# A change to a kernel

A Trainium2 kernel in raw Bass. Each change is traced through the code before it is run; then its result is given, and at the end why.

## The inputs

From the reference program:

~~~python
D_MODEL = 1024
BATCH = 1
SEQ = 256
DEPTH = 1
N_MIXERS = 2
MLSTM_HEADS = 4
MLSTM_DK = 128
MLSTM_DV = D_MODEL // MLSTM_HEADS
MLSTM_CHUNK = 128
QK_WIDTH = MLSTM_HEADS * MLSTM_DK
V_WIDTH = MLSTM_HEADS * MLSTM_DV
N_GATE_COLS = 4 * MLSTM_HEADS
MLSTM_IN_WIDTH = 2 * QK_WIDTH + 2 * V_WIDTH + N_GATE_COLS
FORGET_BIAS = 3.0
POOL_WINDOWS = (2, 4, 8, 16)
POOL_GROUPS = len(POOL_WINDOWS)
POOL_GROUP_WIDTH = D_MODEL // POOL_GROUPS
D_FF = 4 * D_MODEL
PLE_DIM = 256
N_MLSTM_LAYERS = (DEPTH + N_MIXERS - 1) // N_MIXERS
N_POOL_LAYERS = DEPTH // N_MIXERS
EPS = 1e-6
CHUNK = 64
Q_BLOCK = 128
FOX_HEADS = 8
FOX_HEAD_DIM = 64
FOX_WIDTH = FOX_HEADS * FOX_HEAD_DIM
RWKV_HEADS = 8
RWKV_HEAD_DIM = 64
RWKV_WIDTH = RWKV_HEADS * RWKV_HEAD_DIM
W_LORA = 64
A_LORA = 64
G_LORA = 128
GN_EPS = 64e-5
PEER_HEADS = 8
PEER_N_KEYS = 128
PEER_N_EXPERTS = PEER_N_KEYS * PEER_N_KEYS
PEER_HALF = 128
PEER_TOPK = 16
PEER_TOKEN_BLOCK = 128
DN_ALPHA = (2 * DEPTH) ** 0.25
LN_EPS = 1e-5
def setup_inputs(seed=0):
    out = dict(first_inputs(seed))
    for name, value in second_inputs(seed + 1).items():
        if name != "x":
            out[name + "_2"] = value
    return out
def setup_inputs(seed=0):
    import zlib
    import numpy as np
    out = dict(_drawn_inputs(seed))
    spreads = {}
    factors = {'norm_ple': 5.877,
     'ple_gate_b': 26.945,
     'fox_f_bias_2': 38.144,
     'rwkv_w2_2': 8.0,
     'rwkv_k_k_2': 37.732,
     'rwkv_k_a_2': 3.901,
     'rwkv_ln_g_2': 4.872,
     'rwkv_ln_b_2': 33.527,
     'ln1_b_2': 3.963,
     'ln2_b_2': 5.682}
    for name, (base, spread) in spreads.items():
        noise = np.random.default_rng([zlib.crc32(name.encode()), seed]).standard_normal(out[name].shape)
        drawn = base * np.exp(spread * noise) if base else spread * noise
        out[name] = __import__('jax').numpy.asarray(drawn.astype(out[name].dtype))
    for name, factor in factors.items():
        out[name] = (out[name] * factor).astype(out[name].dtype)
    return out
~~~

## The kernel

This version passes the check below. Parts that the changes do not touch are left out, as marked.

~~~python
from contextlib import ExitStack
import concourse.bass as bass
from concourse import mybir
ALU = mybir.AluOpType
ACT = mybir.ActivationFunctionType
F32 = mybir.dt.float32
F32R = mybir.dt.float32r
BF16 = mybir.dt.bfloat16
U32 = mybir.dt.uint32
AX_X = mybir.AxisListType.X
P = 128
S = 256
# ... lines 13 to 27 left out
NEG = -1.0e30
BLK = 16
PH, NK, TOPK = 8, 128, 16
LISTS = 2 * PH
IJG_AT = NK // 8 - 2
COUNTS = [
    ("qk", 8), ("v", 8), ("o", 8), ("mix_out", 8), ("w1", 32), ("w2", 32), ("ple_gate", 8), ("ple", 2),
    ("rwkv", RW_CHUNKS), ("fox_qk", 8), ("fox_v", 4), ("gates", 16), ("p_fox", 4), ("p_rwkv", 4), ("w_o", 8),
    ("peer_q", 16), ("keys", 2), ("u", NK), ("v_table", NK),
# ... lines 37 to 69 left out
def bass_blocks(nc, weights, x_in, p_in, vec_in, rows_in, gate_w_in, lora_in, mb_in, fb_in, out, rest_dram, x2_dram):
    with ExitStack() as ctx:
        base = 16512
        slab = ctx.enter_context(nc.sbuf_tensor("slab", [P, 53208], F32))
        def at(name, shape, dt, offset):
            return nc.alloc_sbuf_tensor_at(name, shape, dt, offset=base + offset)
# ... lines 76 to 79 left out
        WH = at("WH", [P, RING, D], F32R, 40960)
        WL = at("WL", [P, RING, D], F32R, 57344)
        C0 = 73728
        iota_f = at("iota_f", [P, P], F32, C0)
        ST = at("ST", [P, P], F32, C0 + 512)
        ident = at("ident", [P, P], F32, C0 + 1024)
        vec = at("vec", [P, N_VEC], F32, C0 + 1536)
# ... lines 87 to 93 stand in the diff
        A0 = 81664
        M0 = A0 + 114688
        mask_m = at("mask_m", [P, 2, 2, S], F32, M0)
        fpt = at("fpt", [P, 2, 384], F32, M0)
        mask_f = at("mask_f", [P, S], F32, M0 + 4096)
        mask_r = at("mask_r", [P, P], F32, M0 + 5120)
        blk_ones = at("blk_ones", [P, P], F32, M0 + 5632)
# ... lines 101 to 143 left out
        fr = at("fr", [FH, 3, S], F32, C0 + 4160)
# ... lines 145 to 163 left out
        GL = at("GL", [P, NPAIR, NCH], F32, C0 + 7328)
# ... lines 165 to 177 left out
        HS = at("HS", [P, NK, S], F32, A0)
# ... lines 179 to 181 left out
        SC = at("SC", [P, NT, LISTS, NK], F32, R0 + 32768)
# ... lines 183 to 187 left out
        bv = at("bv", [P, NT, PH, TOPK], F32, R0 + 9216)
        be = at("be", [P, NT, PH, TOPK], F32, R0 + 10240)
        bp = at("bp", [P, PH, TOPK], U32, R0 + 3584)
        bai = at("bai", [P, PH, TOPK], U32, R0 + 4096)
        bbi = at("bbi", [P, PH, TOPK], U32, R0 + 4608)
        baf = at("baf", [P, PH, TOPK], F32, R0 + 5120)
# ... lines 194 to 202 stand in the diff
        LB2 = at("LB2", [P, D], F32, 20480)
        PS = ctx.enter_context(nc.psum_tensor("PS", [P, 8, 512], F32))
        iota_ps = PS[:, 3, S:S + P]
        sems = {}
        def sem(name):
            if name not in sems:
                sems[name] = ctx.enter_context(nc.semaphore(name))
            return sems[name]
# ... lines 211 to 216 left out
            return PS[:, bank:bank + 2, :].rearrange("p b (a s) -> p (b a) s", a=2)
        def chunked(x):
            return x.rearrange("p c (n t) -> p (c n) t", t=CH_T)
        def part(x, k):
            return x[:, :, :, k, :].rearrange("p q c t -> p (q c) t")
        def score_bank(h):
# ... lines 223 to 228 stand in the diff
            sp.dma_start(H[:, :, :], x_in.rearrange("(t p) d -> p t d", p=P)).then_inc(sem("x_landed"), 16)
            for n in range(RING):
                sp.dma_start(RAW[:, n, :], weights[n]).then_inc(w_landed[n], 16)
            full = (N_ITEMS // RING) * RING
            with sp.Fori(1, N_ITEMS // RING) as i:
                for slot in range(RING):
                    n = i * RING
                    sp.wait_ge(w_lo, n + (slot + 1 - RING))
                    sp.dma_start(RAW[:, slot, :], weights[bass.ds(n + slot, 1)].rearrange("a p d -> p (a d)")).then_inc(w_landed[slot], 16)
# ... lines 238 to 245 left out
        def _(pool):
            made = sem("pool_made")
            count = [0]
            def link(ins):
                count[0] += 1
                ins.then_inc(made, 1)
                pool.wait_ge(made, count[0])
# ... lines 253 to 256 left out
            keep(ident[:, :], [[-1, P]], 0, 1, ALU.is_equal)
            nc.gpsimd.memset(ones_row[:, :], 1.0).then_inc(sem("ident_ready"), 1)
            link(nc.gpsimd.memset(sel4[:, :, :], 1.0))
            keep(sel4[:, :, :], [[-1, MH], [0, P]], 0, 1, ALU.is_equal)
            link(nc.gpsimd.memset(sel8[:, :, :], 1.0))
            keep(sel8[:, :, :], [[-1, FH], [0, P]], 0, 1, ALU.is_equal)
# ... lines 263 to 290 left out
            def split_low(n, slot):
                pool.wait_ge(w_hi, n + 1)
                nc.gpsimd.tensor_tensor(WL[:, slot, :], RAW[:, slot, :], plain(WH[:, slot, :]),
                                        ALU.subtract).then_inc(w_lo, 1)
# ... lines 295 to 301 left out
        def _(act):
            A = nc.scalar.activation
            feed_at = [0]
            def split_high(n, slot, used=None):
                act.wait_ge(w_landed[slot], landed_value(n))
                if used is not None:
                    act.wait_ge(w_used, used)
                nc.scalar.copy(WH[:, slot, :], RAW[:, slot, :]).then_inc(w_hi, 1)
# ... lines 310 to 325 left out
            act.dma_start(nfin[:, :], rows_in[0:1, :].broadcast_to([P, D])).then_inc(sem("params_landed"), 16)
            def root(src, dst, msem):
                act.wait_ge(sem("ms_ready"), msem)
                A(dst, src, ACT.Sqrt).then_inc(sem("sq_ready"), 1)
            def sumsq(r, name, value):
                for g in range(2):
                    act.wait_ge(sem(name), value if name == "x_landed" else value + g)
                    for t in range(NT):
                        k = slice(g * 512, (g + 1) * 512)
# ... lines 335 to 337 left out
            def evac_high(r, gain, chunks=range(KC)):
                for c in chunks:
                    act.wait_ge(sem("tr_ready"), 4 * r + c // 2 + 1)
                    src = PS[:, 4 + c // 2, (c % 2) * S:(c % 2 + 1) * S]
                    A(XH[:, c, :], src, ACT.Copy, scale=col(gain, c) if gain else 1.0).then_inc(sem("xh_ready"), 1)
# ... lines 343 to 346 left out
            nc.scalar.copy(FWH[:, :, :], gw[:, :, 16:24]).then_inc(sem("gwh_ready"), 1)
# ... lines 348 to 352 left out
            A(GA[:, 2:4, :], f2, ACT.Abs).then_inc(sem("g_act"), 1)
            act.wait_ge(sem("g_act"), 1)
            A(GA[:, 2:4, :], GA[:, 2:4, :], ACT.Exp, scale=-1.0).then_inc(sem("g_act"), 1)
            act.wait_ge(sem("g_act"), 2)
            act.wait_ge(sem("consts_ready"), 1)
            A(GA[:, 2:4, :], GA[:, 2:4, :], ACT.Ln, bias=eps_c[0:MH, 0:1]).then_inc(sem("g_act"), 1)
            feed(FIRST["qk"] + 4)
            act.wait_ge(sem("m_ready"), 1)
            A(GA[:, 0:2, :], GA[:, 0:2, :], ACT.Exp, scale=-1.0).then_inc(sem("emt_ready"), 1)
# ... lines 362 to 371 left out
            for e in range(2 * MH):
# ... lines 373 to 381 left out
                A(WE[:, e % 2], WE[:, e % 2], ACT.Exp, scale=-1.0).then_inc(sem("e_ready"), 1)
# ... lines 383 to 410 left out
            def z_high(m):
                act.wait_ge(sem("zf_ready"), m + 1)
                nc.scalar.copy(ZH[:, m, :], ZF[:, m % 4, :]).then_inc(sem("zh_ready"), 1)
            for m in range(32):
# ... lines 415 to 417 left out
                A(RT[:, m % 4, :], PS[:, 4 + m % 4, 0:S], ACT.Relu).then_inc(sem("relu_ready"), 1)
# ... lines 419 to 426 left out
            nc.scalar.copy(PTH[:, :, :], PS[:, 0, :].rearrange("p (c s) -> p c s", c=2)).then_inc(sem("pth_ready"), 1)
# ... lines 428 to 437 left out
            def times_mu(m):
# ... lines 439 to 443 left out
                A(Z[:, m % 4, 1:S + 1], PS[:, 4 + m % 3, 0:S], ACT.Copy, scale=col("mu", m)).then_inc(sem("z_ready"), 1)
            def kk_squared(c):
                act.wait_ge(sem("sh_ready"), K_AT + c + 1)
                A(kk2[:, c, :], SH[:, K_AT + c, :], ACT.Square, scale=col("k_k", c)).then_inc(sem("kksq_ready"), 1)
            for m in range(RW_CHUNKS):
# ... lines 449 to 453 left out
                if m == 2:
                    act.wait_ge(sem("sh_ready"), 2)
                    A(LT[:, 1, :], SH[:, LORA_AT + 1, :], ACT.Sigmoid).then_inc(sem("lt_ready"), 1)
# ... lines 457 to 474 left out
                if m == 8:
                    act.wait_ge(sem("cum_ready"), 1)
                    A(four(0), cum[:, :, :], ACT.Exp, scale=DECAY).then_inc(sem("growth_ready"), 1)
                if m == 11:
                    act.wait_ge(sem("keys_ready"), 2)
                    A(four(2), cum[:, :, :], ACT.Exp, scale=-DECAY).then_inc(sem("growth_ready"), 1)
# ... lines 481 to 485 left out
            def by_token(n):
                act.wait_ge(sem("tok_mm"), n + 1)
                dst = UV[:, n] if n < NCH else BKT[:, n - NCH]
                nc.scalar.copy(dst.rearrange("p q n -> p (q n)"), PS[:, 7, :]).then_inc(sem("tok_ready"), 1)
            for m in range(8):
                used(FIRST["fox_qk"] + m)
                nc.scalar.copy(fqk[:, m, :], PS[:, 4 + (RW_CHUNKS + m) % 3, 0:S]).then_inc(sem("fqk_out"), 1)
# ... lines 493 to 504 left out
            nc.scalar.copy(GG[:, :, :].rearrange("p c s -> p (c s)"), PS[:, 0:2, :].rearrange("p b n -> p (b n)")).then_inc(
# ... lines 506 to 508 left out
            A(fr[:, 1, :], fr[:, 0, :], ACT.Abs).then_inc(sem("f_act"), 1)
            act.wait_ge(sem("f_act"), 1)
            A(fr[:, 1, :], fr[:, 1, :], ACT.Exp, scale=-1.0).then_inc(sem("f_act"), 1)
            act.wait_ge(sem("f_act"), 2)
            A(fr[:, 1, :], fr[:, 1, :], ACT.Ln, bias=eps_c[0:FH, 0:1]).then_inc(sem("f_act"), 1)
# ... lines 514 to 519 left out
            def f_exp(h):
# ... lines 521 to 523 left out
                A(PS[:, b, 0:P], fp[:, h % 2, 0:P], ACT.Exp, bias=ST[:, s0 + 2:s0 + 3], scale=FD ** -0.5,
                  accum_out=ST[:, s0 + 4:s0 + 5])
                A(PS[:, b, P:384], fp[:, h % 2, P:384], ACT.Exp, bias=ST[:, s0 + 3:s0 + 4], scale=FD ** -0.5,
                  accum_out=ST[:, s0 + 5:s0 + 6]).then_inc(sem("fexp_ready"), 1)
            def f_pt(h):
# ... lines 529 to 531 left out
                nc.scalar.copy(fpt[:, h % 2, :], PS[:, 4, 0:384]).then_inc(sem("fpt_ready"), 1)
            for k, (_, _, dst, adds, _) in enumerate(INVERSE):
# ... lines 534 to 540 left out
                for half in range(2):
                    act.wait_ge(sem(f"inv_mm{half}"), k + 1)
                    units = slice(UNITS * half, UNITS * half + UNITS)
                    nc.scalar.copy(inv[dst][0:64, units, :].rearrange("p u n -> p (u n)"),
                                   PS[0:64, 2 * half, :]).then_inc(sem(f"inv_low{half}"), 1)
            gate_out(1)
            def yf_high(half):
                act.wait_ge(sem("fo_mm"), 4 * half + 4)
                nc.scalar.copy(YFH[:, 2 * half:2 * half + 2, :].rearrange("p c s -> p (c s)"), PS[:, 5, :]).then_inc(
                    sem("yfh_ready"), 1)
            for h in range(FH):
# ... lines 552 to 555 left out
                if h % 2:
                    act.wait_ge(sem("y_mm"), c + 1)
                    nc.scalar.copy(YT[:, :, c * CH_T:(c + 1) * CH_T],
                                   PS[:, 1, 0:S].rearrange("p (q t) -> p q t", q=NPAIR)).then_inc(sem("yt_ready"), 1)
                f_pt(h)
                if h % 2 == 0:
                    act.wait_ge(sem("u_mm"), c + 1)
                    for h2 in range(2):
                        rows = slice(64 * h2, 64 * h2 + 64)
                        last = nc.scalar.copy(UV[rows, c, :, rows],
# ... lines 566 to 573 left out
            for b in range(2):
                act.wait_ge(sem("yc_ready"), b + 1)
                A(T[0][:, 2 * b:2 * b + 2, :], YC[:, 2 * b:2 * b + 2, :], ACT.Square).then_inc(sem("ysq_ready"), 1)
            feed(FIRST["p_fox"] + 1)
            for b in range(2):
                act.wait_ge(sem("gn_mm"), 3 + b)
                A(PS[:, 2 + b, :], PS[:, 2 + b, :], ACT.Ln, bias=eps_c[:, 1:2], scale=1.0 / RN).then_inc(
                    sem("gn_act"), 1)
            act.wait_ge(sem("gn_act"), 2)
            for b in range(2):
                A(PS[:, 2 + b, :], PS[:, 2 + b, :], ACT.Exp, scale=-0.5).then_inc(sem("rstd_ready"), 1)
            feed(FIRST["p_fox"] + 2)
            for b in range(2):
                act.wait_ge(sem("yr_ready"), b + 1)
                nc.scalar.copy(YRH[:, 2 * b:2 * b + 2, :].rearrange("p c s -> p (c s)"), PS[:, 2 + b, :]).then_inc(
# ... lines 589 to 591 left out
            act.dma_start(LG1[:, :], rows_in[2:3, :].broadcast_to([P, D])).then_inc(sem("ln1_landed"), 16)
            act.dma_start(LB1[:, :], rows_in[3:4, :].broadcast_to([P, D])).then_inc(sem("ln1_landed"), 16)
            evac_high(T_MERGED, None)
            feed(FIRST["w_o"] + 7)
            def layer_norm(k, ms_val):
                act.wait_ge(sem("mean_ready"), k + 1)
                for t in range(NT):
                    last = A(LNS[:, t, :], H[:, t, :], ACT.Square, bias=ST[:, 88 + 2 * k + t:89 + 2 * k + t],
# ... lines 600 to 606 left out
            for m in range(LISTS):
                used(FIRST["peer_q"] + m)
                nc.scalar.copy(QH[:, m, :], PS[:, 4 + m % 4, 0:S]).then_inc(sem("qh_ready"), 1)
            used(FIRST["keys"] + 1)
            for t in range(NT):
                nc.scalar.copy(SC[:, t, :, :].rearrange("p l k -> p (l k)"),
                               PS[:, 4 * t:4 * t + 4, :].rearrange("p b n -> p (b n)")).then_inc(sem("u_bank_free"), 1)
            act.wait_ge(sem("u_bank_free"), NT)
            nc.scalar.copy(iota_ps, iota_f[:, :]).then_inc(sem("iota_placed"), 1)
            U0 = FIRST["u"]
            feed(U0)
            assert feed_at[0] == U0 + RING
            def u_evac(i, half):
                act.wait_ge(w_used, U0 + 4 * i + 2 * half + 2)
                A(HS[:, bass.ds(4 * i + 2 * half, 2), :], PS[:, half, :].rearrange("p (j s) -> p j s", j=2),
                  ACT.Gelu).then_inc(sem("u_bank_free"), 1)
            def park(i, b):
                act.wait_ge(sem("gated"), 4 * i + (2 * b + 2))
# ... lines 625 to 634 stand in the diff
                        park(i - NK // 8, 0)
                    elif parks:
                        park(i - (NK // 8 + 1), 1)
            def split_high_dyn(first, rel, c):
                slot = (first + c) % RING
                act.wait_ge(w_landed[slot], 16 * ((first + c) // RING + 1) + 4 * (rel - c))
                act.wait_ge(w_used, rel + (first + 1 - RING))
                nc.scalar.copy(WH[:, slot, :], RAW[:, slot, :]).then_inc(w_hi, 1)
            with act.Fori(0, IJG_AT - 2) as i:
                u_body(i)
            act.wait_ge(sem("bv_ready"), 1)
            A(be[:, :, :, :], be[:, :, :, :], ACT.Exp).then_inc(sem("bexp_ready"), 1)
            with act.Fori(IJG_AT - 2, IJG_AT) as i:
                u_body(i)
            act.wait_ge(sem("ijg_ready"), 1)
# ... lines 650 to 661 stand in the diff
            act.wait_ge(w_used, FIRST["v_table"])
            act.dma_start(LG2[:, :], rows_in[4:5, :].broadcast_to([P, D])).then_inc(sem("ln2_landed"), 16)
            act.dma_start(LB2[:, :], rows_in[5:6, :].broadcast_to([P, D])).then_inc(sem("ln2_landed"), 16)
            V0 = FIRST["v_table"]
            def c_high(j, slot, first=False):
                if not first:
                    act.wait_ge(w_used, j + (V0 + 1 - RING))
                nc.scalar.copy(CH[:, slot, :], HS[:, j, :] if isinstance(j, int) else HS[:, bass.ds(j, 1), :].rearrange(
                    "p a s -> p (a s)")).then_inc(sem("ch_ready"), 1)
            def fetch(block_, b):
                src = rest_dram[block_] if isinstance(block_, int) else \
                    rest_dram[bass.ds(block_, 1)].rearrange("a p n -> p (a n)")
                act.dma_start(stage[:, b, :, :].rearrange("p j a -> p (j a)"), src).then_inc(sem(f"fetched{b}"), 16)
            act.wait_ge(sem("gated"), S // 4)
            for c in range(RING):
                c_high(c, c, True)
            for b in range(2):
                act.wait_ge(sem(f"parked{b}"), 16 * (S // 16))
            for b in range(2):
                fetch(b, b)
            with act.Fori(0, NK // 8 - 1) as i:
# ... lines 683 to 688 left out
            for c in range(4):
                split_high_dyn(V0, NK // 2 + c, c)
            act.wait_ge(sem("rest_gated"), S // 8)
            act.dma_start(H[:, :, :].rearrange("p t d -> p (t d)"), x2_dram).then_inc(sem("x2_back"), 16)
            for c in range(4):
                c_high(NK // 2 + c, c)
            with act.Fori(NK // 8, NK // 4 - 1) as i:
# ... lines 696 to 700 left out
        def _(pe):
            mm = nc.tensor.matmul
            tp = nc.tensor.transpose
            def transposes(r, src, name, value, scale=None, chunks=range(KC)):
                pe.wait_ge(sem(name), value)
                for c in chunks:
                    for t in range(NT):
                        dst = PS[:, 4 + c // 2, (c % 2) * S + t * P:(c % 2) * S + (t + 1) * P]
                        part = src[:, t, c * P:(c + 1) * P]
                        if scale is None:
                            last = tp(dst, part, ident[:, :])
                        else:
                            last = mm(dst, part, scale[:, t, :], start=True, stop=True)
# ... lines 714 to 717 left out
            def split(pairs, dst, start, stop):
                for k, (a, b) in enumerate(pairs):
                    last = mm(dst, a, b, start=start and k == 0, stop=stop and k == len(pairs) - 1)
                return last
            def form_a(first, groups, per_group, xh, xl, bank=lambda g: 2 * (g % 2), free=None, seed=None, ready=None):
                n = first
# ... lines 724 to 742 left out
            def form_b(first, count, place, free, ready=None):
                for m in range(count):
                    n = first + m
# ... lines 746 to 983 left out
            def inverse_step(k, half):
# ... lines 985 to 992 left out
                for u in range(UNITS):
                    unit = UNITS * half + u
                    for h2 in range(2):
                        rows = slice(64 * h2, 64 * h2 + 64)
                        right = eye[rows, :] if b == "I" else inv[b][rows, unit, :]
                        last = mm(PS[rows, 2 * half + h2, u * CH_T:(u + 1) * CH_T], inv[a][rows, unit, :], right,
# ... lines 999 to 1009 left out
            def state_in(c):
                wait("s_ready", c)
                for q in range(NPAIR):
                    for h2 in range(2):
                        rows = slice(64 * h2, 64 * h2 + 64)
                        dst = PS[rows, 0, q * 64:(q + 1) * 64]
                        if c:
                            mm(dst, CR[:, q, c, 0, :], S2[:, q, rows], start=True, stop=True)
                        last = mm(dst, PK[:, c, h2, q, 0:64], UV[:, c, q, rows], start=(c == 0), stop=True,
                                  skip_group_check=True)
                last.then_inc(sem("z_mm"), 1)
            def solve(c):
                wait("zs_ready", c + 1)
                wait("yt_ready", c)
                for q in range(NPAIR):
                    for h2 in range(2):
                        rows = slice(64 * h2, 64 * h2 + 64)
                        last = mm(PS[rows, h2, S + q * 64:S + (q + 1) * 64], MINV[rows, c * NPAIR + q, :],
                                  ZS[rows, q, :], start=True, stop=True)
                last.then_inc(sem("u_mm"), 1)
            def state_out(c):
                wait("u_ready", c + 1)
                if c < NCH - 1:
                    for q in range(NPAIR):
                        last = mm(PS[:, 2, q * P:(q + 1) * P], BKT[:, c, q, :], UV[:, c, q, :], start=True, stop=True)
                    last.then_inc(sem("su_mm"), 1)
                for q in range(NPAIR):
                    if c:
                        mm(PS[:, 1, q * 64:(q + 1) * 64], S2[:, q, :], CR[:, q, c, 1, :], start=True, stop=True)
                    for h2 in range(2):
                        rows = slice(64 * h2, 64 * h2 + 64)
                        last = mm(PS[rows, 1, q * 64:(q + 1) * 64], UV[:, c, q, rows], PK[:, c, h2, q, 64:128],
# ... lines 1042 to 1072 left out
            for b in range(2):
                mm(PS[:, b, :], blk_ones[:, :], YT[:, 2 * b:2 * b + 2, :], start=True, stop=True).then_inc(
# ... lines 1075 to 1077 left out
            for b in range(2):
                wait("ysq_ready", b + 1)
                mm(PS[:, 2 + b, :], blk_ones[:, :], T[0][:, 2 * b:2 * b + 2, :], start=True, stop=True).then_inc(
# ... lines 1081 to 1092 left out
            for i in range(2):
                n = FIRST["keys"] + i
                pe.wait_ge(w_lo, n + 1)
                for j in range(LISTS // 2):
                    l = i * (LISTS // 2) + j
                    wh, wl = WH[:, n % RING, j * NK:(j + 1) * NK], WL[:, n % RING, j * NK:(j + 1) * NK]
                    for t in range(NT):
                        h, lo = QH[:, l, t * P:(t + 1) * P], QL[:, l, t * P:(t + 1) * P]
                        last = split([(h, wh), (h, wl), (lo, wh)], PS[:, 4 * t + l // 4, (l % 4) * NK:(l % 4 + 1) * NK],
                                     True, True)
                last.then_inc(w_used, 1)
# ... lines 1104 to 1116 stand in the diff
                    slot = (U0 + c) % RING
                    if c % 2 == 0:
                        pe.wait_ge(sem("u_bank_free"), 2 * i + (c // 2 + 1))
                    pe.wait_ge(w_lo, 4 * i + (U0 + c + 1))
                    for k in range(KC):
                        wh, wl = WH[:, slot, k * P:(k + 1) * P], WL[:, slot, k * P:(k + 1) * P]
                        last = split([(wh, XH[:, k, :]), (wh, XL[:, k, :]), (wl, XH[:, k, :])],
                                     PS[:, c // 2, (c % 2) * S:(c % 2 + 1) * S], k == 0, k == KC - 1)
                    last.then_inc(w_used, 1)
                    if gates:
                        gates_of(i - NK // 8, c, first)
# ... lines 1128 to 1136 left out
            with pe.Fori(IJG_AT, NK // 8) as i:
                u_body(i)
            u_body(NK // 8, gates=True, first=True)
            with pe.Fori(NK // 8 + 1, NK // 4) as i:
# ... lines 1141 to 1155 left out
            with pe.Fori(1, NK // 4 - 1) as i:
                for c in range(4):
                    v_item(4 * i + c, c)
            for c in range(4):
                v_item(NK - 4 + c, c, stop=(c == 3))
        @block.vector
        def _(dve):
            V = nc.vector
            step = sem("dve_step")
            steps = [0]
            def link(ins):
                steps[0] += 1
                ins.then_inc(step, 1)
                dve.wait_ge(step, steps[0])
# ... lines 1170 to 1174 left out
            def mean_eps(dst, src, scale, eps):
                V.tensor_scalar(dst, src, scale, eps, ALU.mult, ALU.add).then_inc(sem("ms_ready"), 1)
            def root_mean(r):
                rs = ST[:, 16 + 2 * r:18 + 2 * r]
                wait("ss_ready", 2 * r + 1)
                link(V.tensor_scalar(rs, ST[:, 2 * r:2 * r + 2], 1.0 / D, EPS, ALU.mult, ALU.add))
                wait("ss_ready", 2 * r + 2)
                V.scalar_tensor_tensor(rs, ST[:, 8 + 2 * r:10 + 2 * r], 1.0 / D, rs, ALU.mult, ALU.add).then_inc(
                    sem("ms_ready"), 1)
                wait("sq_ready", r + 1 if r == 0 else r + 4)
                link(V.reciprocal(rs, rs))
# ... lines 1186 to 1191 left out
            def low_half(r, gain, chunks=range(KC)):
                for c in chunks:
                    wait("xh_ready", 8 * r + c // 2 * 2 + 2)
                    V.scalar_tensor_tensor(XL[:, c, :], PS[:, 4 + c // 2, (c % 2) * S:(c % 2 + 1) * S],
                                           col(gain, c) if gain else 1.0, plain(XH[:, c, :]), ALU.mult,
                                           ALU.subtract).then_inc(sem("xl_ready"), 1)
# ... lines 1198 to 1201 left out
            V.tensor_tensor(FWL[:, :, :], gw[:, :, 16:24], plain(FWH[:, :, :]), ALU.subtract)
            V.tensor_tensor(GWL[:, :, :], gw[:, :, :], plain(GWH[:, :, :]), ALU.subtract).then_inc(sem("gwl_ready"), 1)
# ... lines 1204 to 1206 left out
            V.tensor_scalar(ST[:, 48:48 + RW_CHUNKS], vec[:, mu:mu + RW_CHUNKS], -1.0, 1.0, ALU.mult, ALU.add)
            link(V.tensor_scalar(ST[:, 100:104], vec[:, ka:ka + 4], -1.0, 1.0, ALU.mult, ALU.add))
            wait("consts_ready", 1)
            link(V.scalar_tensor_tensor(neg_diag[:, :], mask_r[:, 0:CH_T], -1.0, blk16[:, :], ALU.mult, ALU.mult))
            V.scalar_tensor_tensor(neg_off[:, :], mask_r[:, 0:CH_T], -1.0, neg_diag[:, :], ALU.mult, ALU.subtract)
            for h2 in range(2):
                rows = slice(64 * h2, 64 * h2 + 64)
# ... lines 1214 to 1239 left out
            V.tensor_tensor(GA[:, 0:2, :], GA[:, 2:4, :], GA[:, 6:8, :], ALU.add).then_inc(sem("m_ready"), 1)
# ... lines 1241 to 1317 left out
            def add_to_h(first, per_group, alpha=None, half=None, bank=lambda g: 2 * (g % 2)):
                for g in range(2):
                    used(first + per_group * (g + 1) - 1)
                    for t in range(NT):
# ... lines 1322 to 1325 left out
                        else:
                            sums = ST[:, 80 + 2 * g + t:81 + 2 * g + t]
                            last = V.scalar_tensor_tensor(H[:, t, k], H[:, t, k], alpha, src, ALU.mult, ALU.add,
                                                          accum_out=sums)
                    last.then_inc(sem("h_sum" if half is None else half), 1)
# ... lines 1331 to 1333 left out
            def z_low(m):
                wait("zh_ready", m + 1)
                V.tensor_tensor(ZL[:, m, :], ZF[:, m % 4, :], plain(ZH[:, m, :]), ALU.subtract).then_inc(
# ... lines 1337 to 1349 left out
            V.tensor_tensor(PTL[:, :, :], PS[:, 0, :].rearrange("p (c s) -> p c s", c=2), plain(PTH[:, :, :]),
                            ALU.subtract).then_inc(sem("ptl_ready"), 1)
# ... lines 1352 to 1373 left out
            def shift(m):
                wait("z_ready", m + 1)
                V.scalar_tensor_tensor(SH[:, m, :], PS[:, 4 + m % 3, 0:S], ST[:, 48 + m:49 + m], Z[:, m % 4, 0:S],
                                       ALU.mult, ALU.add).then_inc(sem("sh_ready"), 1)
# ... lines 1378 to 1393 left out
            V.tensor_tensor_scan(flat(cum[:, :, :]), resets[:, :], PS[:, 0:2, :].rearrange("p b n -> p (b n)"), 0.0,
                                 ALU.mult, ALU.add).then_inc(sem("cum_ready"), 1)
# ... lines 1396 to 1399 left out
            V.reciprocal(rn8[:, :], rn8[:, :]).then_inc(sem("rn_ready"), 1)
# ... lines 1401 to 1427 left out
            def masked_rwkv(n):
# ... lines 1429 to 1433 left out
                made = PS[:, 3, :].rearrange("p (q n) -> p q n", n=P)
# ... lines 1435 to 1440 left out
            def inverse_inputs(half):
                wait("inv_parts", 8 * half + 8)
                units = slice(UNITS * half, UNITS * half + UNITS)
                V.tensor_tensor(MINV[:, units, :], inv["P0"][:, units, :],
                                eye[:, :].unsqueeze(1).broadcast_to([P, UNITS, CH_T]), ALU.add).then_inc(sem("inv_in"), 1)
# ... lines 1446 to 1460 left out
            V.tensor_scalar(fr[:, 0, :], PS[0:FH, 7, 0:S], fbias[:, 0:1], None, ALU.add).then_inc(sem("fr_ready"), 1)
# ... lines 1462 to 1469 left out
            def f_max(h):
# ... lines 1471 to 1476 left out
                link(V.tensor_tensor_reduce(out=fp[:, h % 2, P:384], in0=PS[:, b, P:384], in1=mask_f[:, :],
                                            scale=1.0, scalar=3.0 * NEG, op0=ALU.add, op1=ALU.max,
# ... lines 1479 to 1489 left out
            for k, (_, _, dst, adds, _) in enumerate(INVERSE):
                for half in range(2):
                    wait(f"inv_mm{half}", k + 1)
                    units = slice(UNITS * half, UNITS * half + UNITS)
                    if adds:
                        wait(f"inv_added{half}", evacuated(k - 1, True))
                        for h2 in range(2):
                            rows = slice(64 * h2, 64 * h2 + 64)
                            X = MINV[rows, units, :].rearrange("p u n -> p (u n)")
# ... lines 1499 to 1507 left out
            def yf_low(half):
                wait("yfh_ready", half + 1)
                V.tensor_tensor(flat(YFL[:, 2 * half:2 * half + 2, :]), PS[:, 5, :],
                                flat(plain(YFH[:, 2 * half:2 * half + 2, :])), ALU.subtract).then_inc(sem("yfl_ready"), 1)
            def next_state(c):
                wait("su_mm", c + 1)
                sums = PS[:, 2, :].rearrange("p (q n) -> p q n", n=P)
# ... lines 1515 to 1536 left out
            for b in range(2):
                wait("gn_mm", b + 1)
                V.scalar_tensor_tensor(two(YC, b), PS[:, b, :], -1.0 / RN, two(YT, b), ALU.mult,
                                       ALU.add).then_inc(sem("yc_ready"), 1)
# ... lines 1541 to 1544 left out
            for b in range(2):
# ... lines 1546 to 1548 left out
                for c in (2 * b, 2 * b + 1):
                    piece = PS[:, 2 + b, (c % 2) * S:(c % 2 + 1) * S]
                    ins = V.scalar_tensor_tensor(piece, piece, col("ln_g", c), BON[:, c, :], ALU.mult, ALU.add)
                link(ins)
                V.tensor_tensor(rstd, rstd, two(GG, b), ALU.mult).then_inc(sem("yr_ready"), 1)
            for b in range(2):
                wait("yrh_ready", b + 1)
                V.tensor_tensor(two(YRL, b), PS[:, 2 + b, :], two(plain(YRH), b), ALU.subtract).then_inc(
                    sem("yrl_ready"), 1)
            for g in range(2):
                used(FIRST["p_fox"] + 2 * g + 1)
                k = slice(g * 512, (g + 1) * 512)
# ... lines 1561 to 1564 left out
            for g in range(2):
                used(FIRST["p_rwkv"] + 2 * g + 1)
                k = slice(g * 512, (g + 1) * 512)
# ... lines 1568 to 1571 left out
                for t in range(NT):
                    last = V.tensor_tensor(XS[:, t, k], XS[:, t, k], flat(T[3 - 2 * g][:, 2 * t:2 * t + 2, :]), ALU.add)
# ... lines 1574 to 1576 left out
            def layer_norm(k, gain, shift, landed, ready):
                s, m, r = ST[:, 80:84], ST[:, 88 + 2 * k:90 + 2 * k], ST[:, 96 + 2 * k:98 + 2 * k]
                wait("h_sum", 2 * k + 2)
                link(V.tensor_tensor(m, s[:, 0:2], s[:, 2:4], ALU.add))
# ... lines 1581 to 1583 left out
                for t in range(NT):
                    ins = V.scalar_tensor_tensor(XS[:, t, :], H[:, t, :], m[:, t:t + 1], gain[:, :], ALU.add, ALU.mult)
# ... lines 1586 to 1589 left out
                link(V.reciprocal(r, r))
                for t in range(NT):
                    V.scalar_tensor_tensor(H[:, t, :], XS[:, t, :], r[:, t:t + 1], shift[:, :], ALU.mult,
                                           ALU.add).then_inc(sem(ready), 1)
            layer_norm(0, LG1, LB1, "ln1_landed", "x2_ready")
            low_half(T_X2, None)
            for m in range(LISTS):
                wait("qh_ready", m + 1)
                V.tensor_tensor(QL[:, m, :], PS[:, 4 + m % 4, 0:S], plain(QH[:, m, :]), ALU.subtract).then_inc(
                    sem("ql_ready"), 1)
            wait("u_bank_free", NT)
            for t in range(NT):
# ... lines 1602 to 1613 left out
                best(lambda l: SC[:, t, l, :], lambda l: tv[:, l, :], lambda l: ti[:, l, :], LISTS, NK)
                V.tensor_copy(tif[:, :, :], ti[:, :, :])
                pair = tv[:, :, :].rearrange("p (h two) k -> p h two k", two=2)
                shape = [P, PH, TOPK, TOPK]
                link(V.tensor_tensor(cand[:, :, :, :], pair[:, :, 0, :].unsqueeze(3).broadcast_to(shape),
                                     pair[:, :, 1, :].unsqueeze(2).broadcast_to(shape), ALU.add))
# ... lines 1620 to 1626 left out
                for which, place in ((0, baf), (1, bbf)):
                    flat3 = tmp1[:, :, :, :].rearrange("p h k a -> p (h k) a")
                    link(V.tensor_tensor(flat3, iota_f[:, 0:TOPK].unsqueeze(1).broadcast_to([P, P, TOPK]),
                                         place[:, :, :].rearrange("p h k -> p (h k)").unsqueeze(2).broadcast_to(
                                             [P, P, TOPK]), ALU.is_equal))
                    link(V.tensor_tensor(tmp1[:, :, :, :], tmp1[:, :, :, :],
                                         keys[:, :, which, :].unsqueeze(2).broadcast_to(shape), ALU.mult))
                    link(V.tensor_reduce(ijg[:, t, which, :], flat3, AX_X, ALU.add))
                last = V.tensor_tensor(be[:, t], bv[:, t], bv[:, t, :, 0:1].broadcast_to([P, PH, TOPK]), ALU.subtract)
            last.then_inc(sem("bv_ready"), 1)
            wait("bexp_ready", 1)
            both = be[:, :, :, :].rearrange("p t h k -> p (t h) k")
            link(V.tensor_reduce(ST[:, 112:128], both, AX_X, ALU.add))
            link(V.reciprocal(ST[:, 112:128], ST[:, 112:128]))
            for t in range(NT):
                last = V.tensor_tensor(ijg[:, t, 2, :].rearrange("p (h k) -> p h k", h=PH), be[:, t],
                                       ST[:, 112 + 8 * t:120 + 8 * t].unsqueeze(2).broadcast_to([P, PH, TOPK]),
# ... lines 1644 to 1672 stand in the diff
                V.tensor_tensor(hs, hs, stage[:, b, :, :], ALU.mult).then_inc(sem("rest_gated"), 1)
            def c_low(j, c):
                dve.wait_ge(sem("ch_ready"), j + 1)
                hs = HS[:, j, :] if isinstance(j, int) else HS[:, bass.ds(j, 1), :].rearrange("p a s -> p (a s)")
                V.tensor_tensor(CL[:, c, :], hs, plain(CH[:, c, :]), ALU.subtract).then_inc(sem("cl_ready"), 1)
            wait("u_bank_free", NT + NK // 4)
            wait("x2_stored", 16)
            wait("iota_placed", 1)
            for c in range(4):
                one_hots(0, c, first=(c == 0))
                if c:
                    gate(0, c - 1, first=True)
# ... lines 1685 to 1691 left out
            def v_low(j, c):
                slot = (FIRST["v_table"] + c) % RING
                dve.wait_ge(w_hi, j + (FIRST["v_table"] + 1))
                V.tensor_tensor(WL[:, slot, :], RAW[:, slot, :], plain(WH[:, slot, :]), ALU.subtract).then_inc(w_lo, 1)
            wait("u_bank_free", NT + NK // 2)
# ... lines 1697 to 1706 left out
            with dve.Fori(S // 16 + 1, NK // 4) as i:
# ... lines 1708 to 1712 left out
            for g in range(2):
                for t in range(NT):
                    k = slice(g * 512, (g + 1) * 512)
                    last = V.scalar_tensor_tensor(H[:, t, k], H[:, t, k], DN_ALPHA, PS[:, 2 * t + g, :], ALU.mult,
                                                  ALU.add, accum_out=ST[:, 80 + 2 * g + t:81 + 2 * g + t])
                last.then_inc(sem("h_sum"), 1)
            layer_norm(1, LG2, LB2, "ln2_landed", "y_ready")
def kernel(**inputs):
# ... lines 1721 to 1724 left out
    def form_a(w):
        k, n = w.shape
# ... lines 1727 to 1733 left out
    parts = {
# ... lines 1735 to 1750 left out
        "keys": a["peer_sub_keys_2"][0].reshape(2, PH, NK, P).transpose(0, 3, 1, 2).reshape(2, P, D),
        "u": a["peer_u_2"][0].reshape(NK, NK, KC, P).transpose(1, 3, 2, 0).reshape(NK, P, D),
        "v_table": a["peer_v_2"][0].reshape(NK, NK, D).transpose(1, 0, 2),
    }
    for name, n in COUNTS:
        assert parts[name].shape == (n, P, D), name
# ... lines 1757 to 1774 left out
    args = [nc.dram_tensor(k, v.shape, mybir.dt.from_np(v.dtype), kind="ExternalInput").ap() for k, v in arrays.items()]
    out = nc.dram_tensor("y", (S, D), F32, kind="ExternalOutput").ap()
    rest = nc.dram_tensor("gates_rest", (S // 8, P, NK // 2 * 8), F32, kind="Internal").ap()
# ... lines 1778 to 1781 left out
~~~

## The check

Each version is built for the chip and then run in the instruction-level simulator with its race detector on. The run must end, and the outputs must be finite and agree with the reference within bounds. A version can fail by a data race, a semaphore race, a deadlock, NaN or inf, wrong values, a read of memory that it has not written, or a refusal by the build. The simulator fills memory that was never written with NaN and refuses most reads of bytes that still belong to an earlier tile.

## Change 1, to the kernel above

~~~diff
--- before.py
+++ after.py
@@ -87,7 +87,8 @@
         ones_row = at("ones_row", [1, P], F32, C0 + 1856)
         IT = at("IT", [P, S], F32, C0 + 4160)
         JT = at("JT", [P, S], F32, C0 + 5184)
-        GT = at("GT", [P, S], F32, C0 + 6208)
+        GH = at("GH", [P, S], F32R, C0 + 6208)
+        GQ = at("GQ", [P, S], F32, C0 + 3072)
         fbias = at("fbias", [FH, 1], F32, C0 + 7232)
         mbias = at("mbias", [MH, 4], F32, C0 + 7264)
         eps_c = at("eps_c", [P, 4], F32, C0 + 7296)
@@ -194,9 +195,9 @@
         bbf = at("bbf", [P, PH, TOPK], F32, R0 + 5632)
         ijg = at("ijg", [P, NT, 3, P], F32, R0 + 6144)
         DG = at("DG", [P, NT, P], F32, C0 + 2560)
-        hot_i = at("hot_i", [P, 2, 2, P], F32, C0 + 1024)
-        hot_j = at("hot_j", [P, 2, 2, NK], F32, 0)
-        stage = at("stage", [P, 2, NK // 2, 8], F32, 2048)
+        hot_i = at("hot_i", [P, 2, 2, P], F32R, C0 + 1024)
+        hot_j = at("hot_j", [P, 2, 2, 2, NK], F32R, 0)
+        stage = at("stage", [P, 2, NK // 2, 8], F32, 4096)
         CH = at("CH", [P, RING, S], F32R, 8192)
         CL = at("CL", [P, RING, S], F32R, 12288)
         LG2 = at("LG2", [P, D], F32, 16384)
@@ -223,6 +224,11 @@
             return 6 if h == 0 else 3
         def plain(ap):
             return ap.bitcast(F32)
+        def made(c, part_):
+            b = 4 + 2 * (c % 2)
+            return PS[:, b:b + 2, :].rearrange("p b (a l j) -> p l j (b a)", a=2, l=2)[:, part_]
+        def at_token(x, t):
+            return x[:, t:t + 1] if isinstance(t, int) else x[:, bass.ds(t, 1)]
         block = ctx.enter_context(nc.Block())
         @block.sync
         def _(sp):
@@ -625,10 +631,27 @@
                 block_ = 2 * i + b
                 act.dma_start(rest_dram[bass.ds(block_, 1)].rearrange("a p n -> p (a n)"),
                               stage[:, b, :, :].rearrange("p j a -> p (j a)")).then_inc(sem(f"parked{b}"), 16)
+            def rest_high(i, c, first=False):
+                act.wait_ge(sem("hot_used"), 8 * i + (2 * c + 2))
+                if c % 2 == 0 and not first:
+                    act.wait_ge(sem(f"parked{c // 2}"), 16 * i)
+                nc.scalar.copy(stage[:, c // 2, :, 4 * (c % 2):4 * (c % 2) + 4],
+                               made(c, 0)[:, NK // 2:NK]).then_inc(sem("rest_high"), 1)
+            def hot_lows(i, c):
+                for g in range(2):
+                    act.wait_ge(sem("hot_ready"), 8 * i + (2 * c + g + 1))
+                    for a in range(2):
+                        t = 16 * i + (4 * c + 2 * g + a)
+                        last = A(hot_j[:, g, a, 1, :], plain(hot_j[:, g, a, 0, :]), ACT.Copy, scale=at_token(GQ, t))
+                    last.then_inc(sem("hot_low"), 1)
             def u_body(i, parks=None):
                 for half in range(2):
                     for c in (2 * half, 2 * half + 1):
                         n = 4 * i + RING + c
+                        if parks is not None:
+                            if c or parks:
+                                rest_high(i - NK // 8 if c else i - (NK // 8 + 1), (c - 1) % 4, c and not parks)
+                            hot_lows(i - NK // 8, c)
                         split_high_dyn(U0, n, c)
                     u_evac(i, half)
                     if parks is not None and half == 1:
@@ -650,12 +673,13 @@
             act.wait_ge(sem("ijg_mm"), 1)
             nc.scalar.copy(IT[:, :], PS[:, 2, 0:S])
             nc.scalar.copy(JT[:, :], PS[:, 2, S:2 * S])
-            nc.scalar.copy(GT[:, :], PS[:, 3, 0:S]).then_inc(sem("ijgT_ready"), 1)
+            nc.scalar.copy(GH[:, :], PS[:, 3, 0:S]).then_inc(sem("ijgT_ready"), 1)
             with act.Fori(IJG_AT, NK // 8) as i:
                 u_body(i)
             u_body(NK // 8, parks=0)
             with act.Fori(NK // 8 + 1, NK // 4) as i:
                 u_body(i, parks=1)
+            rest_high(S // 16 - 1, 3)
             park(S // 16 - 1, 1)
             feed_at[0] = FIRST["v_table"] + RING
             act.wait_ge(sem("x2_stored"), 16)
@@ -1104,13 +1128,14 @@
             U0 = FIRST["u"]
             def gates_of(i, c, first=False):
                 if not first:
-                    pe.wait_ge(sem("gated"), 4 * i + (c - 3))
+                    pe.wait_ge(sem("gated"), 4 * i + (c - 1))
+                elif c >= 2:
+                    pe.wait_ge(sem("gated"), c - 1)
                 for g in range(2):
-                    pe.wait_ge(sem("hot_ready"), 8 * i + (2 * c + g + 1))
+                    pe.wait_ge(sem("hot_low"), 8 * i + (2 * c + g + 1))
                     for a in range(2):
-                        k = 2 * g + a
-                        last = mm(PS[:, 4 + c, k * NK:(k + 1) * NK], hot_i[:, g, a, :], hot_j[:, g, a, :], start=True,
-                                  stop=True)
+                        last = mm(PS[:, 4 + 2 * (c % 2) + g, a * 2 * NK:(a + 1) * 2 * NK], hot_i[:, g, a, :],
+                                  hot_j[:, g, a, :, :], start=True, stop=True)
                     last.then_inc(sem("hot_used"), 1)
             def u_body(i, gates=False, first=False):
                 for c in range(4):
@@ -1644,29 +1669,36 @@
                                        ALU.mult)
             last.then_inc(sem("ijg_ready"), 1)
             wait("ijgT_ready", 1)
-            def at_token(x, t):
-                return x[:, t:t + 1] if isinstance(t, int) else x[:, bass.ds(t, 1)]
+            link(V.tensor_scalar(GQ[:, :], plain(GH[:, :]), 1e-30, None, ALU.max))
+            link(V.reciprocal(GQ[:, :], GQ[:, :]))
+            link(V.tensor_tensor(PS[:, 3, 0:S], PS[:, 3, 0:S], plain(GH[:, :]), ALU.subtract))
+            link(V.tensor_tensor(GQ[:, :], GQ[:, :], PS[:, 3, 0:S], ALU.mult))
+            def tokens(t, n):
+                return slice(t, t + n) if isinstance(t, int) else bass.ds(t, n)
             def one_hots(i, c, first=False):
                 for g in range(2):
                     if not first:
                         dve.wait_ge(sem("hot_used"), 8 * i + (2 * c + g - 1))
+                    t = 16 * i + (4 * c + 2 * g)
+                    shape = [P, 2, NK]
+                    V.tensor_tensor(hot_i[:, g, :, :], iota_ps.unsqueeze(1).broadcast_to(shape),
+                                    IT[:, tokens(t, 2)].unsqueeze(2).broadcast_to(shape), ALU.is_equal)
                     for a in range(2):
-                        t = 16 * i + (4 * c + 2 * g + a)
-                        V.tensor_scalar(hot_i[:, g, a, :], iota_ps, at_token(IT, t), None, ALU.is_equal)
-                        last = V.tensor_scalar(hot_j[:, g, a, :], iota_ps, at_token(JT, t), at_token(GT, t),
-                                               ALU.is_equal, ALU.mult)
+                        last = V.tensor_scalar(hot_j[:, g, a, 0, :], iota_ps, at_token(JT, t + a),
+                                               at_token(plain(GH), t + a), ALU.is_equal, ALU.mult)
                     last.then_inc(sem("hot_ready"), 1)
-            def tokens(t, n):
-                return slice(t, t + n) if isinstance(t, int) else bass.ds(t, n)
             def gate(i, c, first=False):
                 dve.wait_ge(sem("hot_used"), 8 * i + (2 * c + 2))
-                if c % 2 == 0 and not first:
-                    dve.wait_ge(sem(f"parked{c // 2}"), 16 * i)
                 hs = HS[:, 0:NK // 2, tokens(16 * i + 4 * c, 4)]
-                made = PS[:, 4 + c, :].rearrange("p (a j) -> p j a", a=4)
-                V.tensor_tensor(hs, hs, made[:, 0:NK // 2], ALU.mult)
-                k = 4 * (c % 2)
-                V.tensor_copy(stage[:, c // 2, :, k:k + 4], made[:, NK // 2:NK]).then_inc(sem("gated"), 1)
+                first_half, second_half = slice(0, NK // 2), slice(NK // 2, NK)
+                b = 4 + 2 * (c % 2)
+                sums = PS[:, 2, 0:2 * NK].rearrange("p (j a) -> p j a", a=4)
+                link(V.tensor_reduce(sums, PS[:, b:b + 2, :].rearrange(
+                    "p b (a l j) -> p j (b a) l", a=2, l=2)[:, first_half], AX_X, ALU.add))
+                V.tensor_tensor(hs, hs, sums, ALU.mult)
+                dve.wait_ge(sem("rest_high"), 4 * i + (c + 1))
+                rest = stage[:, c // 2, :, 4 * (c % 2):4 * (c % 2) + 4]
+                V.tensor_tensor(rest, rest, made(c, 1)[:, second_half], ALU.add).then_inc(sem("gated"), 1)
             def gate_rest(i, b):
                 dve.wait_ge(sem(f"fetched{b}"), 16 * i + 16)
                 hs = HS[:, NK // 2:NK, tokens(16 * i + 8 * b, 8)]
~~~

### Trace

1. The hunks, in order.
 - Addresses: GT becomes GH (F32R, C0+6208), and GQ is new at C0+3072, 1024 bytes.
 - hot_i becomes F32R. hot_j becomes F32R with a two-way axis l, and stage moves to 4096.
 - Helper `made(c, part_)` is new, and `at_token` moves here from the DVE section.
 - ACT gains `rest_high` (semaphores hot_used, parked, rest_high) and `hot_lows` (hot_ready, hot_low), called from `u_body`. One final `rest_high(S // 16 - 1, 3)` is added.
 - ACT copies PS bank 3 into GH.
 - PE `gates_of` waits on hot_low and a nearer gated value. It writes banks 4+2*(c%2)+g, 256 columns per matmul.
 - DVE computes GQ. `one_hots` builds hot_i with one tensor_tensor. `gate` reduces into bank 2, multiplies HS, and adds into stage.

2. Space. hot_j is 2*2*2*128*4 = 4096 bytes at 0..4096. stage is 2*64*8*4 = 4096 bytes at 4096..8192, and CH starts at 8192. hot_i still ends at C0+3072, where GQ starts. GQ ends at C0+4096, below IT at C0+4160. DG (C0+2560..3584) overlaps GQ; any other owners of that range would be in left-out lines.

3. Operands. Both matmul operands are F32R, and each is written under that dtype (DVE for hot_i and the high hot_j, ACT for the low hot_j). The two pointer scalars JT and plain(GH) are both F32. Each DVE instruction has at most one PSUM tensor input, for example iota_ps with IT, PS bank 3 with GH, or stage with made. Every PSUM write is 4 bytes wide. Nothing here is refused by a stated rule.

4. Layout. PE writes bank b+g, columns a*256 + l*128 + j. `made` rearranges "p b (a l j)" into (b a). Strides 512 and 256 merge into one step of 256, count 4, giving tokens 2g+a. The reduction over l adds the high and low products. The indices agree.

5. Values. GQ holds (g - GH)/max(GH, 1e-30), and the low hot is GH times that, so the sum restores the gate. A tiny GH gives a bounded factor times a tiny residue, with no inf in sight. GQ is written behind `wait("ijgT_ready", 1)`, and ACT reads it only after hot_ready, which follows it.

6. PE bank reuse. Let n = 4i+c. The bank pair was last used by n-2, whose gate brings gated to n-1. PE waits `4 * i + (c - 1)` = n-1. In the first block, c=2 waits 1 and c=3 waits 2. For i=15, c=3, n=63 waits 62. Each matches.

7. Does ACT block itself on parked? In body 17, `rest_high(1, 2)` at c=3 waits parked1 >= 16. `park(i - (NK // 8 + 1), 1)` is the elif arm, run at half 0, hence before c=3. That park waits gated >= 4, which needs rest_high count 4, issued at c=0 of body 17. For parked0, `rest_high(1, 0)` runs at c=1 of body 17, after park(0, 0) at half 1 of body 16. No cycle.

8. Does the three-engine ring close? ACT step n performs rest_high(n-1), which needs hot_used 2n, so PE must have finished gates n-1. PE needs hot_low 2n (issued at ACT step n-1) and gated n-2, meaning gate(n-3), whose rest_high was issued at ACT step n-2. DVE one_hots(n) waits hot_used 2n-1 and 2n, supplied by the same PE work. At the end, the added `rest_high(15, 3)` waits hot_used 128 = 2*64, and `park(15, 1)` then waits gated 64. No deadlock appears.

9. Do hot_j rewrites race ACT? DVE rewrites slot g after hot_used for n-1, g. PE raised that after hot_low for n-1, g, which follows ACT's read. Closed by `pe.wait_ge(sem("hot_low"), ...)`.

10. Who reads the gate banks? For n=0, ACT `rest_high(0, 0, True)` passes `act.wait_ge(sem("hot_used"), 2)` and reads `made(c, 0)`, banks 4 and 5. DVE `gate(0, 0)` passes `dve.wait_ge(sem("hot_used"), 8 * i + (2 * c + 2))`, also 2, and issues `V.tensor_reduce` over `PS[:, b:b + 2, :]`, banks 4 and 5. DVE's wait on rest_high stands only after the reduce and the multiply. ACT does not wait for the reduce either. Do the disjoint columns, 64..127 against 0..63 of each l, help? The Trainium skill's PSUM page says any two engines on one bank and quadrant collide, ScalarE read against VectorE read included, even at disjoint columns. All 128 partitions are used by both. Nothing orders this pair, so it is a PSUM bank conflict, open from the first gate block. The old `gate` had DVE alone read these banks.

11. Does `link` order the reduce before the multiply? `link` does `steps[0] += 1` while the code is built, then `dve.wait_ge(step, steps[0])`, a constant. gate(0, c) is unrolled for the first block; the dynamic DVE loop over later blocks is in left-out lines. The `isinstance(t, int)` branches and `bass.ds` show that DVE runs these helpers with a loop register. Suppose step stands at K on entry, with four gates per body. Trip 1 waits for K+1..K+4 and is right. In trip 2 the first reduce would make K+5, but the wait is for K+1, already met by K+4. `V.tensor_tensor(hs, hs, sums, ALU.mult)` may then read bank 2 before the reduce has written it. The VectorE page says the DRAIN does not make a same-engine read-after-write safe. A middle trip and the last are alike.

12. After such a loop the semaphore is far above steps[0]. Every `link` in `layer_norm(1, ...)` is then met in advance, including the one between `link(V.reciprocal(r, r))` and its use. That is a further unordered read-after-write.

13. Remaining: sums in bank 2 replaces columns that held the IT source. ACT's third copy raises ijgT_ready after those reads, and ACT's queue is strict FIFO. u_evac uses banks 0 and 1, so bank 2 has no other user in this phase. In the stage update, `rest` is read after rest_high >= n+1, so ACT's write is ordered first.

14. Weighing. Slots, counts, layout and values hold. Two ordering faults remain. The first met is ACT's rest_high read against DVE's tensor_reduce in banks 4 and 5, both released by the same hot_used value. The second is the constant wait of `link` inside a run-time loop, leaving sums unordered from the second trip. Both are unordered accesses in PSUM, and the forecast is that the race detector reports a data race.

Verdict before the run: it fails with a data race (chance of passing: 5 in 100).

### Result

The version failed with a data race.

~~~text
PsumBankConflict: PSUM bank conflict (core 0): Activation READ(PS) and the earlier DVE READ(PS) both use PSUM bank 4, partitions 0-31, and nothing orders them: the earlier instruction is DVE instruction #811 and engine Activation is only synchronized with DVE instructions through #804.
Prior Instruction I-9116 : DVE TensorReduce wait:S[hot_used]>=2 out=[dt.float32@PS_set+1024:[[4096, 128], [1, 256]]] in=[dt.float32@PS_set+2048:[[4096, 128], [1, 64], [256, 4], [128, 2]]] op=AluOpType.add axis=AxisListType.X  update:S[dve_step]++1
Current Instruction I-1795 : ACT TensorCopy wait:S[hot_used]>=2 out=[dt.float32@stage_177_set:[[1024, 128], [8, 64], [1, 4]]] in=[dt.float32@PS_set+2112:[[4096, 128], [1, 64], [256, 4]]]  update:S[rest_high]++1
  Fil
~~~

## Trying a fix

Step 10 found the reported pair: ACT I-1795 and DVE I-9116 (#811) both wait only for `hot_used` >= 2 and read bank 4, while ACT is synchronized through #804. Step 11 found the constant `link` wait in `gate`. A repair needs ACT's read before the reduce, and a count that follows the block or an explicit drain.

~~~diff
--- before.py
+++ after.py
@@ -1694,8 +1694,9 @@
                 b = 4 + 2 * (c % 2)
                 sums = PS[:, 2, 0:2 * NK].rearrange("p (j a) -> p j a", a=4)
-                link(V.tensor_reduce(sums, PS[:, b:b + 2, :].rearrange(
-                    "p b (a l j) -> p j (b a) l", a=2, l=2)[:, first_half], AX_X, ALU.add))
+                dve.wait_ge(sem("rest_high"), 4 * i + (c + 1))
+                V.tensor_reduce(sums, PS[:, b:b + 2, :].rearrange(
+                    "p b (a l j) -> p j (b a) l", a=2, l=2)[:, first_half], AX_X, ALU.add).then_inc(sem("gate_summed"), 1)
+                dve.wait_ge(sem("gate_summed"), 4 * i + (c + 1))
                 V.tensor_tensor(hs, hs, sums, ALU.mult)
-                dve.wait_ge(sem("rest_high"), 4 * i + (c + 1))
                 rest = stage[:, c // 2, :, 4 * (c % 2):4 * (c % 2) + 4]
                 V.tensor_tensor(rest, rest, made(c, 1)[:, second_half], ALU.add).then_inc(sem("gated"), 1)
~~~

With the `rest_high` wait first, ACT finishes its read before DVE touches the pair; PE reuses the pair only after `gated`. No signal to another engine lay between the old and new place of the wait, so no cycle appears. `gate_summed` rises once per gate and its wait follows i and c, so every trip is ordered and later `link` counts stay true. The risks are one more semaphore, the rewrite of `sums` after the previous multiply's read, and left-out loop lines. Chance of passing: 82 in 100.

The patched version failed with a data race.

~~~text
RaceCondition: Single-core race (core 0)
WRITE(PS) without proper synchronization with prior op READ(PS) which is DVE instruction #812, but this WRITE is only synchronized with DVE instructions through #811.
Prior Instruction I-9119 : DVE TensorTensor wait:S[gate_summed]>=1 out=[dt.float32@HS_157_set:[[32768, 128], [256, 64], [1, 4]]] in=[dt.float32@HS_157_set:[[32768, 128], [256, 64], [1, 4]], dt.float32@PS_set+1024:[[4096, 128], [1, 256]]] op=AluOpType.mult 
Current Instruction I-9131 : DVE TensorReduce wait:S[rest_high]>=2 out=[dt.float32@PS_set+1024:[[4096, 128], [1, 256]]] in=[dt.float32@PS_set+3072:[[4096, 128], [1, 64], [256, 4], [128, 2]]] op=AluOpType.add axis=AxisListType.X  update:S[gate_summed]++1
~~~

### A second try, on top of the first

The first fault is gone: the message now reports another one, and the first patch fell short of it. DVE #812, I-9119, is the multiply of `gate(0, 0)`, which reads `sums` at PS+1024. I-9131 is the reduce of `gate(0, 1)`, which writes those 1024 bytes again. The reduce of the first gate raised `gate_summed` and its wait covers #811, but the multiply raised nothing and DVE awaits no increment behind it before the next reduce, so no wait covers #812. `rest_high` >= 2 speaks for ACT, not for that read. Every later gate has the same pair, since all use one `sums`. The repair tried here counts the multiply's completion before the next reduce. Counting both steps on `gate_summed` gives 8i+2c+1 after the reduce and 8i+2c+2 after the multiply, never zero, without a second range for `sums` or another semaphore.

~~~diff
--- before.py
+++ after.py
@@ -1697,6 +1697,7 @@
                 V.tensor_reduce(sums, PS[:, b:b + 2, :].rearrange(
                     "p b (a l j) -> p j (b a) l", a=2, l=2)[:, first_half], AX_X, ALU.add).then_inc(sem("gate_summed"), 1)
-                dve.wait_ge(sem("gate_summed"), 4 * i + (c + 1))
-                V.tensor_tensor(hs, hs, sums, ALU.mult)
+                dve.wait_ge(sem("gate_summed"), 8 * i + (2 * c + 1))
+                V.tensor_tensor(hs, hs, sums, ALU.mult).then_inc(sem("gate_summed"), 1)
+                dve.wait_ge(sem("gate_summed"), 8 * i + (2 * c + 2))
                 rest = stage[:, c // 2, :, 4 * (c % 2):4 * (c % 2) + 4]
                 V.tensor_tensor(rest, rest, made(c, 1)[:, second_half], ALU.add).then_inc(sem("gated"), 1)
~~~

Gate n = 4i+c enters with `gate_summed` at 2n, the reduce makes 2n+1 and the multiply 2n+2, so each DVE wait is met by the instruction just before it. The next reduce then follows the last read of `sums`, in unrolled and looped gates alike, up to 128. No other engine is involved, so no cycle arises. What remains is a further hidden ordering fault or left-out loop lines that call `gate` in an unexpected order. Chance of passing: 85 in 100.

The patched version passed the check.

The pass, which is no chip run, bears out that the multiply's own increment and the wait for it close the rewrite of `sums`; the wait before the multiply orders the reduce's write before the multiply's read. With the moved `rest_high` wait, this cures the faults shown. Given up is the overlap of ACT's copy with the reduce, which was the fault, and with the multiply, which reads bank 2 and was no fault. The first try said that a repair needs ACT's read before the reduce; a signal from the reduce that ACT awaits would order the two reads as well. It also said that every trip is ordered, which did not hold for the rewrite of `sums`. That `link` fails here rested on left-out loop lines; no run tested its replacement alone.

## Why change 1 failed

The rule that decides the first fault is on the Trainium skill's PSUM page: two engines may not access one bank and quadrant at the same time, even when both read and their columns are disjoint. The old `gate` did both reads on DVE, so its queue kept them apart.

A second fault came from placing `sums` in one fixed range of bank 2. The check wants the last read of a range by an instruction such as DVE's multiply to be ordered by a wait or an explicit drain before the range is written again, on one engine too. The reduce's own increment does not speak for the multiply issued after it, and the increment on gated, which does follow the multiply, is not awaited by the next reduce. The old `gate` kept no intermediate sums.

A chip would be harmed by the first fault if the two reads overlap in time: the PSUM page measured ScalarE-read against VectorE-read raising `PSUM_COLLISION`, with wrong data for the readers. For the second fault, harm on a chip is not shown: the multiply and the next reduce are in one DVE queue with the stage addition between them, so the last wait may only satisfy the race detector. No version was run on a chip.

The trace in hindsight. The forecast was right, and step 10 decided it. Steps 11 and 12 rested on left-out lines for the dynamic DVE loop, and no run showed their fault. The patched version cannot have it in `gate`, since both values awaited on `gate_summed` follow i and c. Step 13 looked for other users of bank 2 but did not follow the rewrite of `sums` by the next gate, which the first try's run then reported. So step 14's statement that two ordering faults remain is false: this was a third, already in change 1. The final pass, which keeps the addresses, F32R operands, gate layout and the ACT and PE waits, settles for the simulator the doubts of steps 2 to 8.

To carry over. When part of a PSUM evacuation moves from one engine to another, check that all accesses by the two engines to the same bank and quadrant are ordered by semaphores, even if both only read and their columns are disjoint. Where an intermediate range is reused, order its last read before the next write as well. In a run-time loop, check that a wait for something done anew in each trip has a value that follows the loop register, unless the semaphore is reset between trips.
